# A change to a kernel

A Trainium2 kernel in Tile. Each change is traced through the code before it is run; then its result is given, and at the end why.

## The inputs

From the reference program:

~~~python
D_MODEL = 1024
BATCH = 1
SEQ = 256
DEPTH = 1
GRID_W = 64
CTX_LEN = 256
EPS = 1e-6
S5_WIDTH = D_MODEL // 2
S5_GROUP = 16
S5_GROUPS = S5_WIDTH // S5_GROUP
S5_STATE = 64
GDN_HEADS = 4
GDN_DK = 128
GDN_DV = 128
GDN_QK = GDN_HEADS * GDN_DK
GDN_V = GDN_HEADS * GDN_DV
GDN_CONV_CH = 2 * GDN_QK + GDN_V
CONV_K = 5
CHUNK = 64
N_EXPERTS = 32
TOP_K = 4
D_EXPERT = D_MODEL
SWIGLU_LIMIT = 7.0
SWIGLU_ALPHA = 1.702
N_BRANCH = 2
IN_SPLITS = (S5_WIDTH, GDN_CONV_CH, GDN_V, 2 * GDN_HEADS, 2 * GDN_HEADS, N_BRANCH * D_MODEL)
IN_COLS = sum(IN_SPLITS)
kernel_name = "hybrid_s5_gdn_moe_prefix_dit_block"
_first_inputs = setup_inputs
_narrow_inputs = setup_inputs
~~~

The reference program's inputs, by name, type and shape:

~~~text
x: float32 [1, 256, 1024]
c: float32 [1, 1024]
ctx: float32 [1, 256, 1024]
c_ctx: float32 [1024]
w_mod: float32 [1, 1024, 6144]
b_mod: float32 [1, 6144]
norm1: float32 [1, 1024]
w_in: float32 [1, 1024, 4624]
s5_lam_re: float32 [1, 2, 32, 64]
s5_lam_im: float32 [1, 2, 32, 64]
s5_log_step: float32 [1, 2, 32]
s5_b_re: float32 [1, 2, 32, 64, 16]
s5_b_im: float32 [1, 2, 32, 64, 16]
s5_c_re: float32 [1, 2, 32, 16, 64]
s5_c_im: float32 [1, 2, 32, 16, 64]
s5_d: float32 [1, 512]
s5_w_glu: float32 [1, 512, 512]
s5_b_glu: float32 [1, 512]
gdn_conv: float32 [1, 5, 1536]
gdn_a_log: float32 [1, 2, 4]
gdn_dt_bias: float32 [1, 2, 4]
gdn_norm: float32 [1, 128]
w_branch_a: float32 [1, 512, 1024]
w_branch_b: float32 [1, 512, 1024]
w_out: float32 [1, 1024, 1024]
norm2: float32 [1, 1024]
w_router: float32 [1, 1024, 32]
b_router: float32 [1, 32]
w_gate_up: float32 [1, 32, 1024, 2048]
b_gate_up: float32 [1, 32, 2048]
w_down: float32 [1, 32, 1024, 1024]
b_down: float32 [1, 32, 1024]
norm_f: float32 [1024]
~~~

## The kernel

This version passes the check below. Parts that the changes do not touch are left out, as marked.

~~~python
import math
from contextlib import ExitStack, contextmanager
import concourse.bass as bass
import concourse.tile as tile
from concourse import mybir
F32 = mybir.dt.float32
F32R = mybir.dt.float32r
I32 = mybir.dt.int32
U32 = mybir.dt.uint32
AF = mybir.ActivationFunctionType
OP = mybir.AluOpType
PSUM = bass.MemoryType.PSUM
DRAM = bass.MemoryType.DRAM
D = 1024
# ... lines 15 to 18 left out
def dram(ap, off, dims):
    return bass.AP(tensor=ap.tensor, offset=ap.offset + off, ap=dims)
class Kern:
    def __init__(self, tc, I, out):
        self.tc, self.nc, self.I, self.out = tc, tc.nc, I, out
# ... lines 24 to 26 left out
            self.con = es.enter_context(tc.tile_pool(name="con", bufs=1))
            self.dr = es.enter_context(tc.tile_pool(name="dr", bufs=1, space=DRAM))
            self.ps = es.enter_context(tc.tile_pool(name="ps", bufs=2, space=PSUM))
            self.consts()
            self.wk = es.enter_context(tc.tile_pool(name="wk", bufs=1))
# ... lines 32 to 34 left out
    TAGS = dict(s1=(1024, 2), s5=(512, 4), p5=(512, 3), g1=(1024, 2), g5=(512, 3), c2=(256, 4), rw=(544, 2), cs=(4, 3),
                sg=(256, 1), sd=(128, 1), kq=(1024, 1))
    REGS = ("H0", "H1", "R0", "R1", "R2", "R3", "U", "XC", "XL", "V", "Q", "PA", "PB", "GA", "K")
    def w(self, shape, name, tag=None, dt=F32):
        if tag is None:
            return self.con.tile(list(shape), dt, name=name)
        size, bufs = self.TAGS[tag]
        n = 1
        for x in shape[1:]:
            n *= x
        assert n <= size, (name, n)
        return self.wk.tile(list(shape), dt, name=name, tag=tag, bufs=bufs)
    def r(self, reg, name):
        assert reg in self.REGS
        return self.wk.tile([128, 2048], F32, name=name, tag="r" + reg, bufs=1)
    LD = 5
    def ld(self, name, dt=F32):
        return self.wk.tile([128, 2048], dt, name=name, tag="ld", bufs=self.LD)
    def pt(self, tag, name="ps"):
        return self.ps.tile([128, 512], F32, name=name, tag=tag, bufs=2)
# ... lines 55 to 68 left out
    def tt(self, out, a, b, op, eng=None):
        (eng or self.nc.vector).tensor_tensor(out, a, b, op=op)
    def act(self, out, in_, func, **kw):
        self.nc.scalar.activation(out, in_, func, **kw)
    def consts(self):
        nc, con, I = self.nc, self.con, self.I
# ... lines 75 to 87 left out
            nc.gpsimd.affine_select(self.st[s], self.ones[s, :64], pattern=[[-sg, 64]], compare_op=OP.is_gt,
                                    fill=0.0, base=0, channel_multiplier=sg)
        self.up = con.tile([128, 128], F32, name="up")
        nc.gpsimd.affine_select(self.up, self.ones, pattern=[[1, 128]], compare_op=OP.is_gt,
                                fill=0.0, base=0, channel_multiplier=-1)
        self.eye = con.tile([128, 16], F32, name="eye")
        nc.vector.tensor_copy(self.eye, self.ident[:, 0:16])
        for cg in range(1, 4):
# ... lines 96 to 109 stand in the diff
        self.tr(p[:, :128], rows, self.ident)
        nc.vector.tensor_copy(self.cols[:, r0:r0 + r], p[:, :r])
    VECS = [("c", 8), ("c_ctx", 8), ("norm1", 8), ("gdn_conv", 60), ("gdn_norm", 1)]
# ... lines 113 to 121 stand in the diff
    def front(self):
# ... lines 123 to 137 stand in the diff
        for x in self.ORDER.split():
            n, _, times = x.partition("*")
            n, _, pr = n.partition("@")
            for _ in range(int(times or 1)):
                p0 = tc.cur_priority
                if pr:
                    tc.cur_priority = p0 + int(pr)
                self.rank = tc.cur_priority
                if n in step:
                    next(step[n])()
                else:
                    getattr(self, n)()
                if pr:
                    tc.cur_priority = p0
        self.rank = None
        assert not any([list(x) for x in step.values()])
# ... lines 154 to 163 stand in the diff
        nc.gpsimd.memset(self.sc, 0.0)
        c0 = self.col["c"]
# ... lines 166 to 172 stand in the diff
                    ps.append(self.pt("o"))
                if (j, b) == ((0, 0) if nb == 1 else (4, 1)):
                    bm = self.w([128, 512], "modrow", tag)
                    nc.gpsimd.memset(bm, 0.0)
                    for x in range(2):
# ... lines 178 to 184 stand in the diff
                    self.mm(p[32 * q:32 * q + 32], self.sc[:, j, 1 - b:33 - b], t[:, 512 * q:512 * q + 512],
                            start=(j == 0 and b == 0), stop=last, tile_position=(0, 32 * q))
                if last:
                    self.modrow = bm
                    self.tt(bm, bm, p, OP.add)
                    if nb == 2:
                        self.modd = self.dr.tile([2, 4, 512], F32, name="modd")
                        for x in range(2):
# ... lines 193 to 203 stand in the diff
            self.tr(p[:, 128 * b:128 * b + 128], self.modrow[:, 128 * b:128 * b + 128], self.ident)
        v = p.rearrange("p (b q r) -> p q b r", q=4, r=32)
        self.hsh = self.con.tile([128, 2, 8], F32, name="hsh")
        self.ha = self.con.tile([128, 2, 8], F32, name="ha")
        n1 = self.col["norm1"]
        for wh in range(2):
            nc.vector.tensor_copy(self.hsh[:, wh].rearrange("p (q b) -> p q b", b=4), v[:, 0:2, :, wh])
            nc.vector.scalar_tensor_tensor(
# ... lines 212 to 216 left out
    def modvecs(self):
        nc = self.nc
        v = [[self.w([128, 512], nm, tag) for _ in range(2)]
             for nm, tag in (("gt1", "s5"), ("sh2", "s5"), ("a2", "p5"), ("n2", "g5"))]
        for h in range(2):
            for i in range(3):
                nc.scalar.dma_start(v[i][h], dram(self.modd, i * D + 512 * h, [[0, 128], [1, 512]]))
            nc.scalar.dma_start(v[3][h], dram(self.I["norm2"], 512 * h, [[0, 128], [1, 512]]))
            nc.vector.scalar_tensor_tensor(v[2][h], v[2][h], 1.0, v[3][h], op0=OP.add, op1=OP.mult)
        self.gt1, self.sh2, self.a2 = v[:3]
    def load_x(self):
# ... lines 228 to 236 stand in the diff
        for t, a, b, off in ((0, 0, 128, 64), (1, 0, 64, 192), (1, 64, 128, 0)):
            x, v = dram(ap, off * D, [[D, b - a], [1, D]]), tile(t, a, b)
            eng.dma_start(v, x) if load else eng.dma_start(x, v)
    def load_h(self):
# ... lines 241 to 247 stand in the diff
        rs = self.w([128, 4], "rs")
        self.rstd(rs, ss, 1.0 / D)
# ... lines 250 to 257 stand in the diff
        for j in range(8):
            p = self.pt("pg"[j % 2])
            for t in range(4):
                self.tr(p[:, 128 * t:128 * t + 128], xn[t // 2][:, t % 2, 128 * j:128 * j + 128],
# ... lines 262 to 267 stand in the diff
                for s, w in ((C, 1), (L, 0)):
                    a, b = self.ha[:, w, j:j + 1], self.hsh[:, w, j:j + 1]
                    self.act(hhj[:, s].bitcast(F32R), x[:, s], AF.Identity, scale=a, bias=b)
# ... lines 271 to 279 stand in the diff
            v, u = (x[i].rearrange("p (j t) -> p j t", j=4) for x in (h, hi))
            self.act(v[:, :, :256].bitcast(F32R), u[:, :, 256:], AF.Copy)
        self.hx2 = self.hl
    def rstd(self, out, ss, scale):
        G = self.nc.gpsimd
        G.tensor_scalar(out, ss, scale, EPS, op0=OP.mult, op1=OP.add)
        self.tt(out, out, self.mhalf[:, :out.shape[-1]], OP.pow, G)
    def rs2(self, out, ss):
        self.nc.vector.scalar_tensor_tensor(out, ss[:, 0:1], EPS, ss[:, 1:2], op0=OP.add, op1=OP.add)
        self.tt(out, out, self.mhalf[:, :1], OP.pow, self.nc.gpsimd)
# ... lines 290 to 305 stand in the diff
        self.tt(outr, outr, tmp, OP.subtract, eng)
        self.tt(outi, ar, bi, OP.mult, eng)
        self.tt(tmp, ai, br, OP.mult, eng)
        self.tt(outi, outi, tmp, OP.add, eng)
    def s5_prep(self):
        nc, wk = self.nc, self.wk
        V = nc.vector
        L = self.L
        k_ = [0]
        def new():
            k_[0] += 1
            return L[:, k_[0] - 1]
# ... lines 318 to 325 left out
        V.tensor_scalar(k, k, 12582912.0, None, op0=OP.add)
# ... lines 327 to 353 left out
        PW = self.r("R3", "PW")[:, :576].rearrange("p (c s g) -> p c s g", c=2, s=9)
        tmp = self.w([128, 4, 32], "pwt", "c2")
# ... lines 356 to 359 left out
        for n in (1, 2, 4):
            x = slice(1, 1 + n)
            o = slice(1 + n, 1 + 2 * n)
            br = PW[:, 0, n:n + 1].to_broadcast([128, n, 32])
            bi = PW[:, 1, n:n + 1].to_broadcast([128, n, 32])
            self.cmul(PW[:, 0, o], PW[:, 1, o], PW[:, 0, x], PW[:, 1, x], br, bi, tmp[:, :n])
# ... lines 366 to 380 left out
        self.cmul(self.BB[:, :, 0], self.BB[:, :, 1], self.raw[:, 0], self.raw[:, 1], frb, fib,
                  self.w([128, 32, 16], "bbt", "s5"))
        self.PD = PD
    def s5_C(self):
        nc = self.nc
        CC = [self.w([128, 32, 16], "CC", "s5") for _ in range(3)]
        for t, i, x in zip(CC, (2, 2, 3), (1.0, -1.0, -1.0)):
            self.act(t, self.raw[:, i], AF.Copy, scale=x)
        self.CC, self.R = CC, {}
# ... lines 390 to 396 stand in the diff
        CC = self.CC
        s0 = 0 if d == 0 else 1
        rr, ri = (self.r(x, f"R{d}") for x in reg)
        vr = rr.rearrange("p (g j c) -> p g j c", g=16, j=8)
        vi = ri.rearrange("p (g j c) -> p g j c", g=16, j=8)
        for hb in range(4):
            t4 = self.w([128, 4, 8, 16], "rtmp", "g5")
            eng = self.eng(self.ENG_R, 4 * d + hb)
            h = slice(4 * hb, 4 * hb + 4)
            gh = slice(16 * d + 4 * hb, 16 * d + 4 * hb + 4)
            self.tt(vr[:, h], self.bc(CC[0][:, gh]), self.pw(d, 0, s0, hb), OP.mult, eng)
            self.tt(t4, self.bc(CC[2][:, gh]), self.pw(d, 1, s0, hb), OP.mult, eng)
            self.tt(vr[:, h], vr[:, h], t4, OP.add, eng)
            self.tt(vi[:, h], self.bc(CC[2][:, gh]), self.pw(d, 0, s0, hb), OP.mult, eng)
            self.tt(t4, self.bc(CC[1][:, gh]), self.pw(d, 1, s0, hb), OP.mult, eng)
            self.tt(vi[:, h], vi[:, h], t4, OP.add, eng)
        self.R[d, 0] = rr.rearrange("p (g k) -> p g k", g=16)
# ... lines 414 to 420 stand in the diff
        for cg in range(4):
            gm = (cg % 2) * 2 + cg // 2
            nc.sync.dma_start(dsk[32 * cg:32 * cg + 16], dram(self.I["s5_d"], gm * 16, [[1, 16], [64, 8]]),
                              allow_slow_non_contiguous=True)
        kd = self.dr.tile([32, 4, 8, 240], F32, name="kd")
        for b in range(2):
            for d in range(2):
                q = self.pt("s")
# ... lines 429 to 439 left out
                k0 = KS[b][:, :, 112:128]
                if d == 0:
                    self.act(KS[b][:, :, 112:240], qv, AF.Copy)
# ... lines 443 to 446 left out
                else:
                    self.act(KS[b][:, :, 0:112], qv[:, :, 0:112], AF.Copy)
                    self.tt(k0, k0, qv[:, :, 112:128], OP.add)
            nc.scalar.dma_start(kd[:, :, 4 * b:4 * b + 4].rearrange("h c s k -> c h (s k)"), KS[b].rearrange("p s k -> p (s k)"))
# ... lines 451 to 456 left out
    def s5_P(self, d):
        nc = self.nc
        s0 = 1 if d == 0 else 0
        dst = [self.r(x, f"P{d}").rearrange("p (g n) -> p g n", g=16) for x in (("PA", "PB") if d == 0 else ("R2", "V"))]
        for hb in range(4):
            gh = slice(16 * d + 4 * hb, 16 * d + 4 * hb + 4)
            v = [self.w([128, 4, 8, 16], f"pt{i}", "s5") for i in range(3)]
            self.cmul(v[0], v[1], self.bc(self.BB[:, gh, 0]), self.bc(self.BB[:, gh, 1]),
                      self.pw(d, 0, s0, hb), self.pw(d, 1, s0, hb), v[2], self.eng(self.ENG_P, 4 * d + hb))
            for c in range(2):
                q = self.pt("s")
                for i in range(4):
                    self.tr(q[:, 128 * i:128 * i + 128], v[c][:, i].rearrange("p j c -> p (j c)"),
                                        self.ident)
                self.act(dst[c][:, 4 * hb:4 * hb + 4], q.rearrange("p (g n) -> p g n", g=4), AF.Copy)
# ... lines 472 to 479 stand in the diff
    def split(self, hi, lo, x):
        self.act(hi, x, AF.Copy)
# ... lines 482 to 489 stand in the diff
        left = {n: iter([c + x // 2 if x % 2 == 0 else None for x in range(b)]) for n, (c, b) in self.W_IN.items()}
        for x in self.ORDER.split():
            n, _, times = x.partition("*")
            n = n.partition("@")[0]
            for _ in range(int(times or 1)):
                for c in [next(left[n], None)] if n in left else []:
                    if c is not None:
                        yield c
    def win_load(self):
        c = next(self.wins, None)
        if c is not None:
            t = self.ld("win")
            self.nc.sync.dma_start(t, dram(self.I["w_in"], c * 128 * 2048, [[2048, 128], [1, 2048]]))
            self.winq.append((c, t.rearrange("p (x j c) -> p x j c", x=2, j=8)))
        return c is not None
    def win(self, n, b):
# ... lines 506 to 510 left out
        w = self.ld("wsp", F32R).rearrange("p (x j c) -> p x j c", x=2, j=8)
# ... lines 512 to 514 left out
    def three(self, w, out):
        wh, wl = w
        prod = [(a[j], b[j]) for js in (range(4), range(4, 8)) for a, b in ((wh, self.hh), (wl, self.hh), (wh, self.hl))
                for j in js]
        for i, (a, b) in enumerate(prod):
# ... lines 520 to 533 left out
    def proj_u(self):
# ... lines 535 to 537 left out
        def step(b):
            if b == 0:
                ut.append(self.r("XL", "ut").rearrange("p (b j c) -> p b j c", b=4, j=8))
            if b < 4:
                p = self.proj_cm("u", b)
                self.act(ut[0][:, b], p.rearrange("p (c j) -> p j c", j=8), AF.Copy)
                nc.scalar.dma_start(us[b], ut[0][:, b])
                return
            self.U = self.r("U", "U").rearrange("p (g c) -> p g c", g=32)
            for j in range(8):
# ... lines 548 to 556 stand in the diff
            for q in range(4):
                j = 2 * q + i
                self.mm(p[32 * q:32 * q + 32], w[:, j], h[j].bitcast(F32), start=(n == 0), stop=(n == 3),
                        tile_position=(0, 32 * q))
        self.baT = self.w([128, 512], "baT", "g5")
        self.act(self.baT, p, AF.Copy)
    def conv(self, nm, c0, dst, h):
        nc = self.nc
        cw = self.col["gdn_conv"]
        rows = slice(4, 8) if nm == "q" else slice(0, 8)
        nr = rows.stop - rows.start
        rt = self.raws[h % 2]
        if nm == "q":
            a, b = (x.rearrange("p (r t) -> p r t", t=64) for x in self.proj_lat("q", h))
            self.act(rt[:, rows, 2:66], a, AF.Copy)
            self.tt(rt[:, rows, 2:66], rt[:, rows, 2:66], b, OP.add)
        else:
            pv = self.proj_cm(nm, h).rearrange("p (r t) -> p r t", t=64)
            self.act(rt[:, rows, 2:66], pv, AF.Copy)
# ... lines 576 to 578 left out
        acc = self.w([128, 8, 64], "cacc", "p5")
        for k in range(5):
            sc = self.cols[:, cw + k * 12 + blk:cw + k * 12 + blk + 1]
            if k == 0:
                self.act(acc[:, rows], rt[:, rows, 0:64], AF.Copy, scale=sc)
            else:
                nc.vector.scalar_tensor_tensor(acc[:, rows], rt[:, rows, k:k + 64], sc, acc[:, rows],
                                               op0=OP.mult, op1=OP.add)
        th = self.w([128, 8, 64], "cth", "p5")
        self.act(th[:, rows], acc[:, rows], AF.Tanh, scale=0.5)
        nc.vector.scalar_tensor_tensor(dst[h].rearrange("p (r t) -> p r t", t=64), th[:, rows], 1.0,
                                       acc[:, rows], op0=OP.add, op1=OP.mult)
    def l2(self, nm, dst, n):
        nt = n // 128
        pc = self.pt("g")
        for h in range(4):
            sq = self.w([128, 512], "sq", "p5")
# ... lines 596 to 598 left out
        rn = self.w([128, 16], "rn" + nm)[:, :4 * nt]
        self.nc.vector.tensor_scalar(rn, pc[:, :4 * nt], 4 * EPS, None, op0=OP.add)
        self.tt(rn, rn, self.mhalf[:, :4 * nt], OP.pow, self.nc.gpsimd)
        for h in range(4):
# ... lines 603 to 606 left out
            if nm == "q":
# ... lines 608 to 610 left out
    def proj_k(self):
        self.raws = [self.w([128, 8, 68], f"raw{i}", "rw") for i in range(2)]
        for t in self.raws:
            self.nc.gpsimd.memset(t, 0.0)
        def step(h):
            if h == 0:
                k = self.r("K", "kT")
# ... lines 618 to 620 left out
    def l2k(self):
        self.l2("k", self.kT, 512)
    def l2q(self):
# ... lines 624 to 638 left out
    def gate(self):
        def step(h):
            x, y = self.proj_lat("gate", h)
            gx, th = (self.w([128, 256], n, "p5") for n in ("gx", "gth"))
# ... lines 643 to 647 left out
    def br(self):
        self.gs, self.gsr = [], []
        def step(b):
            if b % 8 == 0:
                g = self.r(("PA", "PB")[b // 8], "gs").rearrange("p (b t) -> p b t", b=8)
                self.gsr.append(g)
                self.gs += [g[:, i] for i in range(8)]
            x, y = self.proj_lat("br", b)
# ... lines 656 to 659 left out
    def branch_a(self):
        nc, I = self.nc, self.I
        wa = []
        def step(b):
            if b == 0:
                for x in ("H0", "H1"):
                    t = self.r(x, "wa")
                    wa.extend([t[:, :D], t[:, D:]])
                for q in range(4):
                    gm = (q % 2) * 2 + q // 2
                    nc.sync.dma_start(wa[q], dram(I["w_branch_a"], gm * 16 * D, [[64 * D, 8], [D, 16], [1, D]]))
# ... lines 671 to 676 left out
    def s5_in0(self):
        self.s5_in(0, self.P[0])
    def s5_in1(self):
        self.s5_in(1, self.P[1])
    def s5_in(self, d, P):
        if d == 0:
            self.XC = self.r("Q", "XC").rearrange("p (s d c g) -> p s d c g", d=2, c=2, g=16)
            self.XL = self.r("XL", "XL").rearrange("p (s d c g) -> p s d c g", d=2, c=2, g=16)
        XC, XL = self.XC, self.XL
        for c in range(2):
            for hb in range(2):
                p = self.pt("s")
                for s in range(8):
                    g2 = 8 * hb + s
                    for par in range(2):
                        self.mm(p[64 * par:64 * par + 64, 64 * s:64 * s + 64],
                                P[c][:, g2, 64 * par:64 * par + 64], self.U[:, 2 * g2 + par],
# ... lines 694 to 697 left out
                if d == 0:
                    self.act(XL[:, 1:32, d, c, g], pv[:, 32:63], AF.Copy)
                    self.act(XL[:, 0:1, d, c, g], pv[:, 63:64], AF.Copy)
                else:
                    self.act(XL[:, 0:31, d, c, g], pv[:, 33:64], AF.Copy)
                    self.act(XL[:, 31:32, d, c, g], pv[:, 32:33], AF.Copy)
    def s5_scan(self):
        nc, wk = self.nc, self.wk
        XC, XL = self.XC, self.XL
# ... lines 707 to 728 left out
        ENG[0].tensor_copy(XL[:, 24, 0], XC[:, 31, 0])
        ENG[1].tensor_copy(XL[:, 23, 1], XC[:, 0, 1])
    def s5_steps(self):
        G = self.nc.gpsimd
        XL = self.XL
        A8 = self.A8.rearrange("p c n (d g) -> p c n d g", d=2)
        u1, u2 = (self.w([128, 2, 2, 16], f"scu{i}") for i in range(2))
        def at(s0, s1):
            s0, s1 = (s0 - 8) % 32, (s1 - 8) % 32
            v = XL[:, 0]
# ... lines 739 to 750 left out
    def s5_out(self):
        nc, wk, I = self.nc, self.wk, self.I
        z = self.w([128, 8, 8, 16], "z", "s1")
        for b in range(2):
            p = self.pt("s")
            for sl in range(4):
                slot = 4 * b + sl
                for cg in range(4):
                    g = 4 * slot + (cg % 2) * 2 + cg // 2
                    o = p[32 * cg:32 * cg + 32, 128 * sl:128 * sl + 128]
                    self.mm(o, self.U[:, g, 32:64], self.T[cg // 2][:, 8 * (cg % 2) + slot],
                            start=(sl == 0), stop=False, skip_group_check=True, tile_position=(0, 32 * cg))
            for sl in range(4):
                slot = 4 * b + sl
                for d in range(2):
                    for c in range(2):
                        for cg in range(4):
# ... lines 768 to 770 left out
                            self.mm(o, self.XL[r, :, d, c, g2], self.R[d, c][r, g2],
# ... lines 772 to 775 left out
    def s5_glu(self):
        nc, I, z = self.nc, self.I, self.z
# ... lines 778 to 785 left out
        wg = self.ld("wglu").rearrange("p (q c) -> p q c", q=4)
        wg = [wg[:, q] for q in range(4)]
        bg = self.w([128, 4], "bg")
        for q in range(4):
            gm = (q % 2) * 2 + q // 2
            nc.sync.dma_start(wg[q], dram(I["s5_w_glu"], gm * 16 * 512, [[64 * 512, 8], [512, 16], [1, 512]]))
            nc.sync.dma_start(bg[:, q:q + 1], dram(I["s5_b_glu"], gm * 16, [[64, 8], [1, 16], [1, 1]]),
# ... lines 793 to 805 left out
        for hf in range(2):
            p = self.pt("p")
            for q2 in range(2):
                for t in range(2):
                    self.tr(p[:, 256 * q2 + 128 * t:256 * q2 + 128 * t + 128],
                                        gl[t][:, 2 * hf + q2].rearrange("p s c -> p (s c)"), self.ident)
            for q2 in range(2):
                q = 2 * hf + q2
# ... lines 814 to 816 left out
    def gdn_e(self):
        nc, wk, I = self.nc, self.wk, self.I
        V = nc.vector
# ... lines 820 to 833 left out
        for d in range(2):
# ... lines 835 to 837 left out
            nc.sync.dma_start(al[s, 0], dram(I["gdn_a_log"], 4 * d, [[0, 64], [1, 4]]))
            nc.sync.dma_start(al[s, 1], dram(I["gdn_dt_bias"], 4 * d, [[0, 64], [1, 4]]))
        V.tensor_scalar(beta, braw, -87.0, None, op0=OP.max)
        self.act(beta, beta, AF.Exp, scale=-1.0)
        V.tensor_scalar(beta, beta, 1.0, None, op0=OP.add)
# ... lines 843 to 851 left out
        V.tensor_scalar(t2, t1, 2.0, None, op0=OP.add)
# ... lines 853 to 858 left out
        V.scalar_tensor_tensor(t3, t3, 1.0, t1, op0=OP.add, op1=OP.mult)
        V.tensor_scalar(t0, t0, 0.0, None, op0=OP.max)
        V.scalar_tensor_tensor(t0, t3, 2.0, t0, op0=OP.mult, op1=OP.add)
# ... lines 862 to 877 left out
        A = self.r("R3", "A").rearrange("p (x j) -> p x j", j=64)
        stb = self.st[:, None, :].to_broadcast([128, 8, 64])
        for h in range(4):
            G = self.eng(self.ENG_E, h)
# ... lines 882 to 893 left out
    def gdn_a(self):
        nc, V, A = self.nc, self.nc.vector, self.gd[0]
# ... lines 896 to 906 left out
        for d in range(2):
            for b in range(2):
                s = slice(64 * d + 32 * b, 64 * d + 32 * b + 32)
                c = slice(32 * b, 32 * b + 32)
                src = A[s, :, c]
                if d == 1:
                    V.transpose(At[s], src)
                    src = At[s]
                nc.scalar.dma_start(ad[d, b].rearrange("x i j -> i x j"), src)
        M = self.w([128, 32, 32], "M", "g1")
# ... lines 917 to 924 stand in the diff
            self.tt(tv, M[:, j + 1:, j:j + 1].to_broadcast([128, ni, ncol]),
                    Y[:, j:j + 1, :ncol].to_broadcast([128, ni, ncol]), OP.mult)
            self.tt(Y[:, j + 1:, :ncol], Y[:, j + 1:, :ncol], tv, OP.subtract)
        yd = self.dr.tile([2, 2, 32, 32, 32], F32, name="yd")
        nc.scalar.dma_start(yd.rearrange("d b x i j -> (d b x) i j"), Y)
        self.yd = yd
    def gdn_b0(self):
        nc = self.nc
        V, G = nc.vector, nc.gpsimd
        A, beta, g, eg, ekd, beg, dl = self.gd
        V.tensor_scalar(beta, beta, 0.5, None, op0=OP.mult)
        self.vb = vb = [self.r(x, "vb").rearrange("p (x h v) -> p x h v", x=4, h=4) for x in ("R2", "XC")]
        self.kd = kd = [self.r(x, "kd").rearrange("p (x v) -> p x v", v=128) for x in ("XL", "U")]
        self.nW = kb = [self.r(x, "nW").rearrange("p (x v) -> p x v", v=128) for x in ("R0", "R1")]
        def tokmaj(src, h, x0, tag):
            p = self.pt(tag)
            for i in range(4):
                a, b = (64 * self.seat(x) for x in (x0 + i, (x0 + i + 1) % 8))
                o = slice(128 * i, 128 * i + 128)
                if b == a + 64:
                    self.tr(p[:, o], src[h][:, a:a + 128], self.ident)
                else:
                    self.mm(p[:64, o], src[h][:, a:a + 64], self.ident, start=True, stop=True)
                    self.mm(p[64:, o], src[h][:, b:b + 64], self.ident, start=True, stop=True)
            return p.rearrange("p (x v) -> p x v", v=128)
        for h in range(4):
            for xh in range(2):
                x0, hx = 4 * xh, slice(8 * (h % 2) + 4 * xh, 8 * (h % 2) + 4 * xh + 4)
# ... lines 953 to 955 left out
                self.tt(kb[h // 2][:, hx], p, sc4(beg), OP.mult)
                self.tt(kd[h // 2][:, hx], p, sc4(ekd), OP.mult)
# ... lines 958 to 964 left out
        for hb in range(2):
            D = self.w([128, 2, 4, 64], "D", "g5")
            W = self.w([128, 2, 4, 64], "W2", "g5")
            for d in range(2):
                e = lat(eg, d, hb)
                for a, b in ((slice(0, 3), slice(1, 4)), (slice(3, 4), slice(0, 1))):
                    self.tt(D[H[d], :, a], e[:, :, b], self.ident[H[d], None, None, H[d]].to_broadcast([64, 2, b.stop - b.start, 64]),
                            OP.mult, G)
                self.tt(W[H[d]], lat(g, d, hb), bc(self.le[H[d]]), OP.mult, G)
            for d in range(2):
                p = self.pt("g")
                self.mm(p, self.ones[H[d]], flat(D[H[d]]), start=True, stop=True)
# ... lines 977 to 992 left out
    def gdn_b1(self):
        nc = self.nc
        V, G = nc.vector, nc.gpsimd
# ... lines 996 to 1004 left out
        Y = (Yt, Yb)
        M1 = [self.w([128, 16, 32], "M1", "s5") for _ in range(2)]
        LH = ((slice(0, 32), slice(32, 64)), (slice(96, 128), slice(64, 96)))
        for grp in range(2):
            p = self.pt("g")
            for d, (rl, rh) in enumerate(LH):
                for x in range(16):
                    hc = 16 * grp + x
                    self.mm(p[rl, 32 * x:32 * x + 32], A[rh, hc, 32 * d:32 * d + 32], Y[d][rh, hc], start=True, stop=True)
            for d, (rl, rh) in enumerate(LH):
# ... lines 1015 to 1021 stand in the diff
            p = self.pt("g")
            for d, (rl, rh) in enumerate(LH):
                G.memset(X[rh, :, rl], 0.0)
                for x in range(16):
                    self.mm(p[rl, 32 * x:32 * x + 32], Y[1 - d][rl, 16 * grp + x], M1[grp][rl, x], start=True, stop=True)
                self.act(X[rl, :, rh], p[rl].rearrange("p (x j) -> p x j", j=32), AF.Copy)
                for r in (rl, rh):
                    V.tensor_copy(X[r, :, r], Y[d][r, 16 * grp:16 * grp + 16])
        slot = lambda h, x: XB[h // 2][:, 8 * (h % 2) + x]
# ... lines 1031 to 1045 left out
        tc, nc, V = self.tc, self.nc, self.nc.vector
# ... lines 1047 to 1102 left out
    def gdn_norm(self, t, po):
        nc, V = self.nc, self.nc.vector
        ss = self.w([128, 4], f"oss{t}")
        rs = self.w([128, 4], f"ors{t}")
        jk = self.w([128, 128], "ojk", "p5")
# ... lines 1108 to 1110 left out
        on = self.w([128, 4, 128], "on", "g5")
# ... lines 1112 to 1118 left out
    def branch_b(self):
        self.wb = wb = [t[:, x:x + D] for t in (self.r("GA", "wb"), self.r("R3", "wb")) for x in (0, D)]
        for q in range(4):
            self.nc.sync.dma_start(wb[q], dram(self.I["w_branch_b"], q * 128 * D, [[D, 128], [1, D]]))
    def branch_b_half(self, t):
        V, ts = self.nc.vector, slice(128 * t, 128 * t + 128)
# ... lines 1125 to 1133 left out
    def merge(self):
        nc, wk, I = self.nc, self.wk, self.I
        V = nc.vector
# ... lines 1137 to 1141 left out
        for j in range(0, 8, 2):
            t = self.ld(f"wo{j}").rearrange("p (j c) -> p j c", j=2)
            nc.sync.dma_start(t, dram(I["w_out"], j * 128 * D, [[D, 128], [128 * D, 2], [1, D]]))
# ... lines 1145 to 1147 left out
        xt = [self.w([128, D], "xt2", "s1") for t in range(2)]
        self.rows(nc.scalar, lambda t, a, b: xt[t][a:b], I["x"], True)
        self.modvecs()
        self.x1 = self.r("H0", "x1").rearrange("p (a d) -> p a d", a=2)
        self.h2 = self.r("H1", "h2").rearrange("p (a d) -> p a d", a=2)
        ss = self.w([128, 2, 2], "ss2")
        rs = self.w([128, 2], "rs2")
        junk = self.w([128, 512], "junk2", "g5")
        half = [slice(512 * hf, 512 * hf + 512) for hf in range(2)]
        ps = [[self.pt(tag) for _ in range(2)] for tag in "gp"]
        self.route_prep()
        for t, js in self.WOUT:
            for hf in range(2):
                for j in js:
                    self.mm(ps[t][hf], mT[j][:, 128 * t:128 * t + 128], wo[j][:, 512 * hf:512 * hf + 512],
                            start=(j == 0), stop=(j == 7))
        x1T = self.r("PB", "x1T").rearrange("p (j t) -> p j t", j=8)
        pl = self.pt("s")
        self.lg = self.w([128, 2, NE], "lg", "c2")
        for t in range(2):
            for hf, c in enumerate(half):
                V.scalar_tensor_tensor(self.x1[:, t, c], ps[t][hf], 0.5, self.gt1[hf], op0=OP.mult, op1=OP.mult)
                self.tt(self.x1[:, t, c], self.x1[:, t, c], xt[t][:, c], OP.add)
                self.act(junk, self.x1[:, t, c], AF.Square, scale=1.0 / 32, accum_out=ss[:, t, hf:hf + 1])
                p = self.pt("o")
                js = slice(4 * hf, 4 * hf + 4)
                for x in range(4):
                    self.tr(p[:, 128 * x:128 * x + 128], self.x1[:, t, 512 * hf + 128 * x:512 * hf + 128 * x + 128], self.ident)
                self.act(x1T[:, js, 128 * t:128 * t + 128], p.rearrange("p (j t) -> p j t", j=4), AF.Copy)
                for j in range(4 * hf, 4 * hf + 4):
# ... lines 1178 to 1180 left out
            for hf, c in enumerate(half):
                self.tt(self.h2[:, t, c], self.x1[:, t, c], self.a2[hf], OP.mult, (2 * t + hf) in self.HPOOL and nc.gpsimd or None)
                V.scalar_tensor_tensor(self.h2[:, t, c], self.h2[:, t, c], rs[:, t:t + 1], self.sh2[hf], op0=OP.mult, op1=OP.add)
    def route_prep(self):
        nc, I, V = self.nc, self.I, self.nc.vector
        rows = self.w([128, 128], "rrows", "c2")
        nc.gpsimd.memset(rows, 0.0)
        nc.scalar.dma_start(rows[:16], dram(self.modd, D, [[128, 16], [1, 128]]))
        nc.scalar.dma_start(rows[16:24], dram(I["norm2"], 0, [[128, 8], [1, 128]]))
        wr = self.w([128, 8, NE], "wr", "c2")
        nc.scalar.dma_start(wr, dram(I["w_router"], 0, [[NE, 128], [128 * NE, 8], [1, NE]]))
        self.lc = self.w([128, NE], "lc")
        nc.scalar.dma_start(self.lc, dram(I["b_router"], 0, [[0, 128], [1, NE]]))
        p = self.pt("s")
        self.tr(p[:, :128], rows, self.ident)
# ... lines 1196 to 1198 left out
        self.wra = self.w([128, 8, NE], "wra", "c2")
# ... lines 1200 to 1204 left out
    WREG = ("K", "XL", "XC", "R2", "U", "R0", "R1", "V", "Q", "R3", "GA") + ("ld",) * 5 + ("PA", "s1", "PB")
# ... lines 1206 to 1210 left out
    def moe_stream(self):
        I = self.I
        self.nw, self.wq = 0, []
        gu = lambda e, j: dram(I["w_gate_up"], (e * D + j * 128) * 2048, [[2048, 128], [1, 2048]])
        dn = lambda e, f: dram(I["w_down"], (e * D + 512 * (f // 2) + 2 * (f % 2)) * D, [[4 * D, 128], [1, 2 * D]])
        src = [gu(0, j) for j in range(8)]
        n = self.AHEAD
        for e in range(NE):
            a = [gu(e + 1, j) for j in range(8)] if e + 1 < NE else []
            src += a[:n] + [dn(e, f) for f in range(4)] + a[n:]
        self.wsrc = iter(src)
    def wtile(self):
        rg = self.WREG[self.nw % len(self.WREG)]
        self.nw += 1
        if rg == "s1":
            return [self.w([128, D], "w", rg) for _ in range(2)]
        return [self.ld("w") if rg == "ld" else self.r(rg, "w")]
    def wload(self, src):
        w = self.wtile()
        if len(w) == 1:
            if self.nw == 12 * NE:
                for f in range(2):
                    self.nc.sync.dma_start(w[0][:, f * D:f * D + D], src[:, f * D:f * D + D])
            else:
                self.nc.sync.dma_start(w[0] if len(src.shape) == 2 else w[0].rearrange("p (f c) -> p f c", f=2), src)
            return lambda i: w[0][:, 512 * i:512 * i + 512]
        for h in range(2):
            self.nc.sync.dma_start(w[h], src[:, 1024 * h:1024 * h + 1024] if len(src.shape) == 2 else src[:, h])
# ... lines 1239 to 1245 left out
    def moe(self):
        tc, nc, I = self.tc, self.nc, self.I
        V = nc.vector
# ... lines 1249 to 1255 left out
        bt = [self.w([128, n], nm, "g1", F32R) for n, nm in ((1024, "bias"), (576, "biad"))]
        bias = [bt[0][:, :512], bt[0][:, 512:], bt[1][:, :512]]
        for i, (nm, r) in enumerate((("b_gate_up", 0), ("b_gate_up", 64), ("b_down", 0))):
            t = self.w([128, 512], "braw", "s5")
            for h in range(2):
                nc.scalar.dma_start(t[64 * h:64 * h + 64], dram(I[nm], 512 * r, [[512, 64], [1, 512]]))
# ... lines 1262 to 1266 left out
        for h in range(2):
            nc.scalar.dma_start(self.gt2[64 * h:64 * h + 64], dram(self.modd, 3 * D + 512 * h, [[0, 64], [1, 512]]))
# ... lines 1269 to 1282 left out
        oh, wo = (self.w([128, 2, 4, NE], n, "c2") for n in ("ohk", "ohw"))
        ek = lambda x: x.rearrange("p t k e -> p t e k")
        for t in range(2):
# ... lines 1286 to 1290 left out
            V.tensor_reduce(msk[:, t], ek(oh)[:, t], op=OP.add, axis=mybir.AxisListType.X)
# ... lines 1292 to 1299 left out
        V.tensor_reduce(es_, ew, op=OP.add, axis=mybir.AxisListType.X)
        V.reciprocal(es_, es_)
        self.tt(ew, ew, es_[:, :, None].to_broadcast([128, 2, 4]), OP.mult)
        for t in range(2):
            self.tt(wo[:, t], oh[:, t], ew[:, t, :, None].to_broadcast([128, 4, NE]), OP.mult)
            V.tensor_reduce(cmb[:, t], ek(wo)[:, t], op=OP.add, axis=mybir.AxisListType.X)
# ... lines 1306 to 1310 left out
        def expert(e):
            keep = None
            if e == NE - 1:
                left = (12 * NE - 1 - self.WREG.index("GA")) % len(self.WREG)
                while self.nw < 12 * NE - left:
                    self.moe_load()
                keep = self.r("GA", "keep")
                self.nf = self.r("R3", "nf")
                nc.scalar.dma_start(self.nf[:, :D], dram(I["norm_f"], 0, [[0, 128], [1, D]]))
# ... lines 1320 to 1346 left out
        for t in (1, 0):
# ... lines 1348 to 1351 left out
            for h in range(2):
                c = slice(512 * h, 512 * h + 512)
                V.scalar_tensor_tensor(y[:, t, c], y[:, t, c], rs[:, t:t + 1], self.nf[:, c], op0=OP.mult, op1=OP.mult)
                for a, b, r in (((0, 128, 64),), ((0, 64, 192), (64, 128, 0)))[t]:
                    (nc.sync, nc.scalar)[h].dma_start(dram(self.out, r * D + 512 * h, [[D, b - a], [1, 512]]), y[a:b, t, c])
    def gather(self, x, pos, cw, io64, keep=None, first=False):
        nc = self.nc
        oh = self.w([128, 2, 2, CAP], "oh", "c2")
# ... lines 1360 to 1362 left out
        xT = self.w([128, 8, CAP], "xT", "p5")
# ... lines 1364 to 1391 left out
        ST = self.w([128, 256], "ST", "c2", F32R) if keep is None else keep[:, :256].bitcast(F32R)
# ... lines 1393 to 1398 left out
    def overflow(self, pos, cmb, cnt, io64):
        tc, nc, I = self.tc, self.nc, self.I
        V = nc.vector
        assert not self.wq
        self.WREG = [r for r in self.WREG if r not in ("GA", "R3")]
# ... lines 1404 to 1407 left out
        V.tensor_reduce(cm, cnt[0:1], op=OP.max, axis=mybir.AxisListType.X)
        V.tensor_copy(cmi, cm)
        most = nc.values_load(cmi, min_val=0, max_val=256)
        with tc.If(most > CAP):
# ... lines 1412 to 1414 left out
            pc = self.w([128, NE, 4], "pc", "c2")
# ... lines 1416 to 1419 left out
            row = self.w([4, 4 * CAP], "row", "c2")
            V.tensor_copy(row.rearrange("p (n s) -> p n s", s=CAP), self.ident[:4, :4, None].to_broadcast([4, 4, CAP]))
            with tc.For_i(0, NE, 1) as e:
# ... lines 1423 to 1425 left out
                for b in range(1, 256 // CAP):
                    with tc.If(ce > CAP * b):
                        pe = self.w([128, 4], "pe", "c2")
                        nc.sync.dma_start(pe, pcd[bass.ds(e, 1)].rearrange("o p k -> (o p) k"))
                        V.tensor_scalar(pe[:, 0:2], pe[:, 0:2], float(-CAP * b), None, op0=OP.add)
                        brow = self.w([4, 512], "brow", "p5")
# ... lines 1432 to 1444 left out
class Expert:
# ... lines 1446 to 1461 left out
    def swiglu(self):
        k, V, pz = self.k, self.k.nc.vector, self.pz
        gt = k.w([128, 512], "gt", "s5")
        sg = k.w([128, 512], "sgm2", "p5")
        self.ut = ut = k.w([128, 512], "ut2", "s5")
        V.tensor_scalar(gt, pz[0], 7.0, None, op0=OP.min)
        k.act(sg, gt, AF.Sigmoid, scale=1.702)
        V.tensor_scalar(ut, pz[1], 7.0, -7.0, op0=OP.min, op1=OP.max)
        V.scalar_tensor_tensor(ut, ut, 1.0, gt, op0=OP.add, op1=OP.mult)
        k.tt(ut, ut, sg, OP.mult)
    def down(self):
# ... lines 1473 to 1481 left out
        for fb in range(4):
            w = self.wdn(fb)
            for f2 in range(2):
                hf, x = fb // 2, 2 * (fb % 2) + f2
                for dh, r in enumerate(self.HALF):
                    k.mm(pd[r], aT[:, x, 64 * hf:64 * hf + 64], w(2 * f2 + dh), start=False, stop=(fb == 3 and f2 == 1))
    def weigh(self):
        k, V = self.k, self.k.nc.vector
        od = k.w([128, 512], "od", "s5")
        V.scalar_tensor_tensor(od, self.pd, self.cs, k.gt2, op0=OP.mult, op1=OP.mult)
# ... lines 1492 to 1497 left out
    def scatter(self):
        k = self.k
        oh, ol = self.od
        for t in (1, 0):
            ps = [k.pt("s"), k.pt("s")]
            for o, last in ((oh, False), (ol, True)):
                for dh, r in enumerate(self.HALF):
# ... lines 1505 to 1508 left out
_INS = ['x', 'c', 'ctx', 'c_ctx', 'w_mod', 'b_mod', 'norm1', 'w_in', 's5_lam_re', 's5_lam_im', 's5_log_step',
        's5_b_re', 's5_b_im', 's5_c_re', 's5_c_im', 's5_d', 's5_w_glu', 's5_b_glu', 'gdn_conv', 'gdn_a_log',
# ... lines 1511 to 1516 left out
LAYOUT = dict(
    w_in=lay_w_in,
    s5_lam_re=lambda np, a: a.reshape(32, 128).T,
    s5_lam_im=lambda np, a: a.reshape(32, 128).T,
    s5_log_step=lambda np, a: a.reshape(32, 2).T,
    s5_b_re=lambda np, a: a.reshape(32, 128, 16).transpose(1, 0, 2),
    s5_b_im=lambda np, a: a.reshape(32, 128, 16).transpose(1, 0, 2),
    s5_c_re=lambda np, a: a.reshape(32, 2, 16, 64).transpose(1, 3, 0, 2).reshape(128, 32, 16),
    s5_c_im=lambda np, a: a.reshape(32, 2, 16, 64).transpose(1, 3, 0, 2).reshape(128, 32, 16),
# ... lines 1526 to 1542 left out
~~~

## The check

Each version is built for the chip and then run in the instruction-level simulator with its race detector on. The run must end, and the outputs must be finite and agree with the reference within bounds. A version can fail by a data race, a semaphore race, a deadlock, NaN or inf, wrong values, a read of memory that it has not written, or a refusal by the build. The simulator fills memory that was never written with NaN and refuses most reads of bytes that still belong to an earlier tile. Tile gives a tile its slot at its first write; tiles of one tag take their slots in the order in which the code first writes them, while other ready work may be reordered; a deadlock over slots is found when the kernel is built.

## Change 1, to the kernel above

~~~diff
--- before.py
+++ after.py
@@ -96,14 +96,14 @@
             self.tt(self.eye, self.eye, self.ident[:, 32 * cg:32 * cg + 16], OP.add)
         self.mhalf = con.tile([128, 16], F32, name="mhalf")
         nc.gpsimd.memset(self.mhalf, -0.5)
-    def smalls(self, src):
+    def smalls(self, src, eng):
         nc, I = self.nc, self.I
         rows = self.w([128, 128], "rows", "s5")
         nc.gpsimd.memset(rows, 0.0)
         r0 = sum(k for n, k in self.VECS[:self.VECS.index(src[0])])
         r = 0
         for n, k in src:
-            nc.sync.dma_start(rows[r:r + k], dram(I[n], 0, [[128, k], [1, 128]]))
+            eng.dma_start(rows[r:r + k], dram(I[n], 0, [[128, k], [1, 128]]))
             self.col[n] = r0 + r
             r += k
         p = self.pt("p")
@@ -113,9 +113,9 @@
     def smalls0(self):
         self.col = {}
         self.cols = self.con.tile([128, 128], F32, name="cols")
-        self.smalls(self.VECS[:2])
+        self.smalls(self.VECS[:2], self.nc.sync)
     def smalls1(self):
-        self.smalls(self.VECS[2:])
+        self.smalls(self.VECS[2:], self.nc.scalar)
         r = self.col["gdn_norm"]
         self.gnh = self.w([128, 1], "gnh")
         self.nc.vector.tensor_scalar(self.gnh, self.cols[:, r:r + 1], 0.5, None, op0=OP.mult)
@@ -123,15 +123,21 @@
         tc, nc = self.tc, self.nc
         self.smalls0()
         self.load_x()
-        self.load_h()
+        self.s5_load()
+        self.smalls1()
         self.mod1()
         self.wins, self.winq, self.pair = self.win_order(), [], {}
+        self.ba_load()
         for _ in range(self.WIN0):
             self.win_load()
-        self.s5_loadc()
+        self.load_h()
+        self.mod1_end()
         self.modulate()
         self.s5_prep()
-        self.P = [self.s5_P(0), self.s5_P(1)]
+        self.s5_C()
+        self.P = [None, self.s5_P(1)]
+        self.P[0] = self.s5_P(0)
+        self.s5_R0()
         step = dict(
             k=self.proj_k(), u=self.proj_u(), v=self.proj_v(), q=self.proj_q(), gate=self.gate(),
             mod=self.mod2(), br=self.br(), ba=self.branch_a())
@@ -154,10 +160,10 @@
         self.gdn_scan()
         tc.cur_priority += 5000
         self.merge()
-    ENG_P, ENG_R, ENG_E = "GVGGVVVV", "GGGGGGGG", "VVGV"
-    ORDER = """proj_ba u*5 mod*2 gdn_e k mod k mod k mod k mod s5_C s5_in0 s5_in1 s5_R0 s5_scan l2k gdn_a
-        v mod v mod v mod v mod lat_only s5_steps s5_R1 q mod q mod q mod q mod l2q s5_K s5_T mod*2 gate*4
-        br@3000*8 s5_out gdn_b0 br@3000*8 gdn_b1 s5_glu@500 ba@500*8"""
+    ENG_P, ENG_R, ENG_E = "GVGVVGVV", "GGGGGGGG", "VVVV"
+    ORDER = """proj_ba u*5 mod*2 gdn_e k mod k mod k mod k mod s5_in0 s5_in1 s5_scan l2k gdn_a s5_R1 s5_steps
+        v mod v mod v mod v mod lat_only s5_K s5_T q mod q mod q mod q mod l2q mod*2 s5_out gdn_b0
+        gate@1000*4 br@3000*16 gdn_b1 s5_glu@500 ba@500*8"""
     def mod1(self):
         nc, I, wk = self.nc, self.I, self.wk
         self.sc = self.con.tile([128, 8, 34], F32, name="sc")
@@ -166,7 +172,7 @@
         self.act(self.sc[:, :, 1], self.cols[:, c0:c0 + 8], AF.Silu)
         self.act(self.sc[:, :, 2], self.cols[:, c0 + 8:c0 + 16], AF.Silu)
         w = I["w_mod"]
-        def run(cb, nb, tag):
+        def run(cb, nb, tag, regs=()):
             ps = []
             def step(j, b):
                 if not ps:
@@ -178,7 +184,7 @@
                         nc.scalar.dma_start(bm[x::32], dram(I["b_mod"], cb + 2048 * (x if nb == 2 else 0), [[512, 4], [1, 512]]))
                     ps.append(bm)
                 p, bm = ps[0], ps[-1]
-                t = self.ld("wm")
+                t = self.r(regs[j], "wm") if j < len(regs) else self.ld("wm")
                 nc.sync.dma_start(t, dram(w, j * 128 * 6144 + cb + b * 2048, [[6144, 128], [1, 2048]]))
                 last = j == 7 and b == nb - 1
                 for q in range(4):
@@ -193,11 +199,10 @@
                             nc.scalar.dma_start(self.modd[x], bm[x::32])
             return (lambda j=j, b=b: step(j, b) for b in range(nb) for j in range(8))
         self.mod_run = run
-        for j, f in enumerate(run(0, 1, "p5")):
+        for f in run(0, 1, "p5", ("R0", "R1", "H0", "H1", "GA")):
             f()
-            if j == self.S5L:
-                self.s5_load()
-                self.smalls1()
+    def mod1_end(self):
+        nc = self.nc
         nc.gpsimd.memset(self.sc[:, :, 2], 0.0)
         p = self.pt("o")
         for b in range(4):
@@ -228,9 +233,9 @@
         nc, I = self.nc, self.I
         self.xt = self.r("V", "xt").rearrange("p (a d) -> p a d", a=2)
         self.ct = self.r("K", "ct").rearrange("p (a d) -> p a d", a=2)
-        self.rows(nc.sync, lambda t, a, b: self.xt[a:b, t], I["x"], True)
+        self.rows(nc.scalar, lambda t, a, b: self.xt[a:b, t], I["x"], True)
         for a in range(2):
-            nc.sync.dma_start(self.ct[:, a], dram(I["ctx"], 128 * D * a, [[D, 128], [1, D]]))
+            nc.scalar.dma_start(self.ct[:, a], dram(I["ctx"], 128 * D * a, [[D, 128], [1, D]]))
     def seat(self, c):
         return c if c < 4 else 4 + (c - 5) % 4
     def rows(self, eng, tile, ap, load):
@@ -241,7 +246,7 @@
         nc, I = self.nc, self.I
         ct = self.ct
         ss = self.w([128, 4], "ss")
-        junk = self.r("H0", "junk")[:, :D]
+        junk = self.r("XL", "junk")[:, :D]
         src = [ct[:, 0], ct[:, 1], self.xt[:, 0], self.xt[:, 1]]
         for t in range(4):
             self.act(junk, src[t], AF.Square, accum_out=ss[:, t:t + 1])
@@ -250,8 +255,6 @@
         xn = [self.r(n, "xn").rearrange("p (a d) -> p a d", a=2) for n in ("U", "XC")]
         for t in range(4):
             nc.vector.tensor_scalar(xn[t // 2][:, t % 2], src[t], rs[:, t:t + 1], None, op0=OP.mult)
-        h = [self.r("H0", "h0"), self.r("H1", "h1")]
-        hi = [self.r("R0", "hh0"), self.r("R1", "hh1")]
         part = lambda t, j: t[j // 4].rearrange("p (j t) -> p j t", j=4)[:, j % 4]
         C, L = slice(0, 256), slice(256, 512)
         raw = [self.r("PA", "hraw0"), self.r("PB", "hraw1")]
@@ -262,6 +265,11 @@
                                     self.ident)
             self.act(part(raw, j), p, AF.Copy)
         def modulate():
+            h = [self.r("H0", "h0"), self.r("H1", "h1")]
+            hi = [self.r("R0", "hh0"), self.r("R1", "hh1")]
+            self.hx = h, hi
+            self.hl = [part(h, j).bitcast(F32R) for j in range(8)]
+            self.hh = [part(hi, j).bitcast(F32R) for j in range(8)]
             for j in range(8):
                 x, hj, hhj = part(raw, j), part(h, j).bitcast(F32R), part(hi, j)
                 f = self.w([128, 512], "hfull", "p5")
@@ -271,9 +279,6 @@
                     (nc.gpsimd if [j, w] in self.HMP else nc.vector).tensor_scalar(f[:, s], x[:, s], a, b, op0=OP.mult, op1=OP.add)
                 self.tt(hj, f, hhj, OP.subtract, nc.gpsimd if j in self.HSP else None)
         self.modulate = modulate
-        self.hx = h, hi
-        self.hl = [part(h, j).bitcast(F32R) for j in range(8)]
-        self.hh = [part(hi, j).bitcast(F32R) for j in range(8)]
     def lat_only(self):
         h, hi = self.hx
         for i in range(2):
@@ -290,16 +295,13 @@
     def s5_load(self):
         nc, I, wk = self.nc, self.I, self.wk
         self.L = self.r("R2", "L")[:, :768].rearrange("p (a b) -> p a b", b=32)
-        nc.sync.dma_start(self.L[:, 0], dram(I["s5_lam_re"], 0, [[32, 128], [1, 32]]))
-        nc.sync.dma_start(self.L[:, 1], dram(I["s5_lam_im"], 0, [[32, 128], [1, 32]]))
+        nc.scalar.dma_start(self.L[:, 0], dram(I["s5_lam_re"], 0, [[32, 128], [1, 32]]))
+        nc.scalar.dma_start(self.L[:, 1], dram(I["s5_lam_im"], 0, [[32, 128], [1, 32]]))
         for a in range(2):
-            nc.sync.dma_start(self.L[64 * a:64 * a + 64, 2], dram(I["s5_log_step"], 32 * a, [[0, 64], [1, 32]]))
+            nc.scalar.dma_start(self.L[64 * a:64 * a + 64, 2], dram(I["s5_log_step"], 32 * a, [[0, 64], [1, 32]]))
         self.raw = self.r("Q", "s5raw").rearrange("p (i x c) -> p i x c", i=4, c=16)
-        for i, nm in enumerate(("s5_b_re", "s5_b_im")):
-            nc.sync.dma_start(self.raw[:, i], dram(I[nm], 0, [[512, 128], [1, 512]]))
-    def s5_loadc(self):
-        for i, nm in enumerate(("s5_c_re", "s5_c_im")):
-            self.nc.sync.dma_start(self.raw[:, 2 + i], dram(self.I[nm], 0, [[512, 128], [1, 512]]))
+        for i, nm in enumerate(("s5_b_re", "s5_b_im", "s5_c_re", "s5_c_im")):
+            nc.scalar.dma_start(self.raw[:, i], dram(I[nm], 0, [[512, 128], [1, 512]]))
     def cmul(self, outr, outi, ar, ai, br, bi, tmp, eng=None):
         self.tt(outr, ar, br, OP.mult, eng)
         self.tt(tmp, ai, bi, OP.mult, eng)
@@ -390,7 +392,7 @@
     def s5_R0(self):
         self.s5_R(0, ("XC", "GA"))
     def s5_R1(self):
-        self.s5_R(1, ("R0", "R1"))
+        self.s5_R(1, ("PB", "R2"))
     def eng(self, who, i):
         return self.nc.vector if who[i] == "V" else self.nc.gpsimd
     def s5_R(self, d, reg):
@@ -414,7 +416,7 @@
         self.R[d, 1] = ri.rearrange("p (g k) -> p g k", g=16)
     def s5_K(self):
         nc, V = self.nc, self.nc.vector
-        KS = self.r("PB", "KS")
+        KS = self.r("R0", "KS")
         KS = [KS[:, 960 * b:960 * b + 960].rearrange("p (s k) -> p s k", s=4) for b in range(2)]
         dsk = self.w([128, 8], "dsk")
         V.memset(dsk, 0.0)
@@ -472,8 +474,8 @@
         return dst
     def s5_T(self):
         nc, kd = self.nc, self.kd_dram
-        self.T = [self.r(x, "T").rearrange("p (g k) -> p g k", g=16) for x in ("PB", "R2")]
-        for hf, eng in ((0, nc.sync), (1, nc.scalar)):
+        self.T = [self.r(x, "T").rearrange("p (g k) -> p g k", g=16) for x in ("R0", "R1")]
+        for hf, eng in ((0, nc.scalar), (1, nc.scalar)):
             for j in range(8):
                 eng.dma_start(self.T[hf][16 * (7 - j):16 * (7 - j) + 16],
                               dram(kd, 3840 * hf + 16 * (7 - j), [[7680, 16], [240, 16], [1, 128]]))
@@ -482,8 +484,7 @@
         self.tt(lo, x, hi.bitcast(F32), OP.subtract)
     W_IN = dict(u=(0, 4), q=(2, 4), k=(4, 4), v=(6, 4), gate=(8, 4), br=(10, 16))
     LOOK = 1
-    S5L = 1
-    WIN0 = 0
+    WIN0 = 2
     HMP = [[2, 0]]
     HSP = [0, 1, 2, 5, 7]
     def win_order(self):
@@ -548,9 +549,11 @@
                 jj = 7 - j
                 nc.scalar.dma_start(self.U[16 * jj:16 * jj + 16], dram(us, j * 64, [[512, 16], [8192, 32], [1, 64]]))
         return (lambda b=b: step(b) for b in range(5))
+    def ba_load(self):
+        w = self.wba = self.w([128, 8, 32], "wba", "c2")
+        self.nc.sync.dma_start(w.rearrange("p j c -> p (j c)"), dram(self.I["w_in"], 18 * 128 * 2048, [[256, 128], [1, 256]]))
     def proj_ba(self):
-        w = self.w([128, 8, 32], "wba", "c2")
-        self.nc.sync.dma_start(w.rearrange("p j c -> p (j c)"), dram(self.I["w_in"], 18 * 128 * 2048, [[256, 128], [1, 256]]))
+        w = self.wba
         p = self.pt("p")
         prod = [(h, i) for h in (self.hh, self.hl) for i in range(2)]
         for n, (h, i) in enumerate(prod):
@@ -917,8 +920,8 @@
         nc.scalar.dma_start(M, ad.rearrange("d b x i j -> (d b x) i j"))
         Y = self.w([128, 32, 32], "Y", "g1")
         tm = self.w([128, 256], "fst", "c2")
-        nc.gpsimd.memset(Y, 0.0)
-        nc.gpsimd.memset(Y.rearrange("p i j -> p (i j)")[:, ::33], 1.0)
+        V.memset(Y, 0.0)
+        V.memset(Y.rearrange("p i j -> p (i j)")[:, ::33], 1.0)
         for j in range(31):
             ni, ncol = 31 - j, j + 1
             tv = tm[:, :ni * ncol].rearrange("p (i c) -> p i c", c=ncol)
@@ -1015,7 +1018,7 @@
                 self.act(M1[grp][rl], p[rl].rearrange("p (x j) -> p x j", j=32), AF.Copy, scale=-1.0)
         XB = []
         for grp in range(2):
-            X = self.r(("GA", "R3")[grp], "XB").rearrange("p (x i) -> p x i", i=128)
+            X = self.r(("GA", "K")[grp], "XB").rearrange("p (x i) -> p x i", i=128)
             XB.append(X)
             G.memset(X[:64, :, 64:], 0.0)
             G.memset(X[64:, :, :64], 0.0)
~~~

### Trace

Step 1. The hunks, in the diff's order.
- `smalls` takes an engine; `rows` (tag s5) is now loaded from `nc.sync` or `nc.scalar`.
- `front` is reordered. `s5_load`, `smalls1`, `mod1` and `ba_load` come before two `win_load` calls, then `load_h`, `mod1_end`, `modulate`, `s5_prep`, `s5_C`, `s5_P(1)`, `s5_P(0)`, `s5_R0`.
- `ENG_P`, `ENG_E` and `ORDER` change: `s5_C` and `s5_R0` leave `ORDER`, and `s5_R1` moves after `gdn_a`.
- `mod1`: the first five `wm` tiles use rR0, rR1, rH0, rH1, rGA, and the other three use `ld`. `mod1_end` is split off.
- `load_x` moves to the scalar queue.
- `load_h`: `junk` moves to rXL, and the h/hi tiles are created inside `modulate`.
- `s5_load` takes in the C loads. R1 goes to (PB, R2), KS to R0, T to R0 and R1.
- `proj_ba` splits into `ba_load` and use. The `Y` memsets move to VectorE. XB goes to GA and K.

Step 2. `smalls`. `eng.dma_start(rows[r:r + k], ...)` gets `self.nc.sync` or `self.nc.scalar`; both are legal DMA issuers in the Trainium skill's DMA engines page. `self.col` is created in `smalls0`, before `smalls1`. Row offsets come from `VECS` and not from call order, so they hold. `mod1` reads `self.col["c"]` after that. This part closes.

Step 3. `mod1`. With `regs` of length 5, j=0 takes rR0, j=4 takes rGA, and j=5, 6, 7 take `ld`. With `LD = 5`, three `ld` tiles plus two `win_load` tiles make exactly five. All the `wm` tiles are read by matmuls inside `mod1`, so they are released whatever follows. `self.r` asserts membership in `REGS`, and all five names are there. `win_load` needs `self.wins`, which is set before it. Only `run(0, 1, ...)` passes `regs`, so the default `()` makes every other call take `ld`. `mod1_end` now sets its own `nc`; the printed part of the old tail uses `self.sc`, `self.modrow` and `self.hsh`, all attributes. `nc.gpsimd.memset(self.sc[:, :, 2], 0.0)` writes after the matmuls on `sc` in program order, and Tile tracks that.

Step 4. `load_h` and `modulate`. Is `self.hx` or `self.hh` read before `modulate` sets it? `modulate` runs in `front` before the `ORDER` loop. The readers printed are `lat_only`, `three` and `proj_ba`, all reached from `ORDER`. `raw` is filled in `load_h`, and `part`, `C`, `L` are closure names bound there. `self.ha` is written in `mod1_end`, before `modulate`. H0 holds `wm` and then `h0`, in code order, with the `wm` reads done. XL holds `junk`, then later `ut`. This closes.

Step 5. Which tiles does the moved `s5_C` hold, and for how long? The code is
`CC = [self.w([128, 32, 16], "CC", "s5") for _ in range(3)]`, each written by `self.act(t, self.raw[:, i], AF.Copy, scale=x)`. The inputs `raw[:, 2]` and `raw[:, 3]` are loaded by the new `s5_load` loop, so the data exists. The tag is `s5=(512, 4)`, four slots. Three CC tiles of 32*16 = 512 elements occupy three of them.

The readers of CC are in `s5_R`: `self.bc(CC[0][:, gh])`, `self.bc(CC[2][:, gh])` and `self.bc(CC[1][:, gh])`. `s5_R` with d=0 runs at the end of the front setup (`self.s5_R0()`); with d=1 it runs in `ORDER`, after `gdn_a`. A tile is released only after all its accessors, so all three CC slots stay taken until `s5_R1` has read them.

Step 6. What needs s5 slots in between? Right after `s5_C` comes `self.P = [None, self.s5_P(1)]`. In `s5_P`, per hb:
`v = [self.w([128, 4, 8, 16], f"pt{i}", "s5") for i in range(3)]`, 4*8*16 = 512 elements each, under the same tag.
First trip, d=1, hb=0: `cmul(v[0], v[1], ..., v[2], eng)` runs
`self.tt(outr, ar, br, OP.mult, eng)`, which first-writes v[0] and takes the fourth slot, provided the earlier s5 tiles (`rows`, `bbt`) are finished with. Its second line, `self.tt(tmp, ai, bi, OP.mult, eng)`, first-writes v[2] and asks for a fifth live slot. The third, `tt(outr, outr, tmp, ...)`, reads v[0] again, so v[0] cannot be released before v[2] exists. v[1] (outi) would be a sixth if v[0] were still held. At least five live tiles are needed against four slots.

Did the old order avoid this? There `self.P = [self.s5_P(0), self.s5_P(1)]` ran with no CC alive, three of four slots, and `s5_C` came later from `ORDER`. The diff does not touch `TAGS`, `s5_C`'s tag or `s5_P`'s tag.

Step 7. Can reordering of ready work free a CC slot? That needs every CC read done, including `s5_R1`. `s5_R(1, ("PB", "R2"))` writes `rr = self.r("PB", "R1")` and R2. Tag rPB has one slot. Its tiles in code order are `hraw1`, the second tile of `s5_P(0)` (`("PA", "PB")`), then R1's. Tag rR2 goes `L`, the first tile of `s5_P(1)` (`("R2", "V")`), then R1's. Tiles of one tag are first written in code order, so R1's tile in R2 has to follow `s5_P(1)`'s tile there. That tile is first written by `self.act(dst[c][:, 4 * hb:4 * hb + 4], q...)`, from transposes of `v[c]`, the values waiting for s5 slots. It is also released only after `s5_in1` has read P.

The chain is: v[2] waits for a CC slot; CC waits for `s5_R1`; `s5_R1` waits for rR2 and rPB; those wait for `s5_P` and its readers; `s5_P` waits for v[2]. Priorities cannot break it. `s5_R0` alone might run early, since it uses XC and GA, but it releases no CC tile because `s5_R1` reads all three as well.

Step 8. Could left-out lines change this? `w` is printed whole: size check, then `self.wk.tile(..., tag=tag, bufs=bufs)`. `TAGS` is printed whole. The omitted helpers `bc` and `pw` could at most add readers. Nothing unseen is needed for the cycle.

Step 9. The remaining places, briefly. `wba` holds one of four c2 slots from `ba_load` to `proj_ba`; `pwt` in `s5_prep` is another, and both fit as far as printed. KS in R0 follows `hh0`, and T in R0 and R1 follows KS and `hh1`. By then `lat_only` has run, but `q`, `gate` and `br` projections still follow, and whether they read R0/R1 depends on `hx2 = self.hl` and on unprinted `proj_lat` lines. `V.memset(Y, 0.0)` is legal on VectorE in SBUF. XB in K comes after `l2k` and `gdn_b0`, while late readers of kT are partly left out. T on one scalar queue is ordered behind the `kd` write by Tile's dependency. None of these comes before step 6.

Step 10. Weighing. The s5 tag needs five live tiles where it has four, on every schedule, and the blocked work is what would free the slots. A stale read of CC is the lesser alternative, since Tile waits for releases and does not overwrite. The forecast is a slot deadlock found at the build, at the first `cmul` of `s5_P(1)`.

Verdict before the run: it deadlocks (chance of passing: 4 in 100).

### Result

The version deadlocked.

~~~text
DeadlockException: Deadlock detected!
Tile pt2_425 (needed by I-427, InstTensorTensor from kernel.py::70) is waiting for a slot of tag 's5' of pool 'wk' (bufs=4); all of that tag's slots are held by CC_415, CC_416, CC_417, pt0_423.
Tile XB_3250 (needed by I-3251, InstMemset from kernel.py::1023) is waiting for a slot of tag 'rGA' of pool 'wk' (bufs=1); all of that tag's slots are held by R0_594.
Tile XB_3294 (needed by I-3295, InstMemset from kernel.py::1023) is waiting for a slot of tag 'rK' of pool 'wk' (bufs=1); all of that tag's slots are held by kT_903.
Tile rtmp_1540 (needed by I-1542, InstTensorTensor from kernel.py::70) is waiting for a slot of tag 'g5' of pool 'wk' (bufs=3); all of that tag's slots are held by rtmp_1519, rtmp_1526, rtmp_1533.
Tile cth_1763 (needed by I-1764, InstActivation from kernel.py::72) is waiting for a slot of tag 'p5' of pool 'wk' (bufs=3); all of that tag's slots are held by cacc_1709, cacc_1757, cth_1715.
Tile dd_1987 (needed by I-1988, InstTensorTensor from kernel.py::70) is waiting for a slot of tag 'dd' (without tag= or offset=, a tile's tag is its name) of pool 'con' (bufs=1); all of that tag's slots are held by dd_1914.
Tile ps_2125 (needed by I-2133, InstMatmult from kernel.py::58) is waiting for a slot of tag 'p' of pool 'ps' (bufs=2); all of that tag's slots are held by ps_2045, ps_2086.
Tile wsp_2670 (needed by I-2671, InstActivation from kernel.py::72) is waiting for a slot of tag 'ld' of pool 'wk' (bufs=5); all of that tag's slots are held by win_2126, win_2640, wsp_2128, wsp_2171, wsp_2642.
If the tiles on a line above must be live at the same time, raise bufs= for their tag or give some of them another tag.
  line 1542, in kernel: with tile.TileContext(nc, schedule_with_timeline_sim=True) as tc:
~~~

## Trying a fix

Steps 5 to 7 found this fault: CC_415, CC_416, CC_417 and pt0_423 hold tag s5's four slots while pt2_425 waits. The repair creates CC after both `s5_P` calls but before `s5_R0`, with `s5_C` still in `front`.

~~~diff
--- before.py
+++ after.py
@@ -135,7 +135,7 @@
         self.modulate()
         self.s5_prep()
-        self.s5_C()
         self.P = [None, self.s5_P(1)]
         self.P[0] = self.s5_P(0)
+        self.s5_C()
         self.s5_R0()
         step = dict(
~~~

Each `s5_P` trip again finds four slots for three tiles, and CC follows once they are released. CC then leaves one s5 slot until `s5_R1`. The new risk is `gdn_e`, which now lies in that span: two live s5 tiles in its left-out lines would deadlock. Late readers of kT could likewise block XB in rK. The printed order of R2, PB, R0 and R1 closes, so passing is likelier than not. Chance of passing: 72 in 100.

The patched version passed the check.

The run bears out that creating `CC` after both `s5_P` calls clears the deadlock, and that the risks the forecast named, `gdn_e` (a guess at left-out lines) and late readers of kT, cause no deadlock. The patch cures the fault; the patched version was not run on a chip. It gives up copying `CC` before `s5_P`'s tiles. A larger `bufs` for `s5` is another place, if space allows. No run tested the other hunks alone.

## Why change 1 failed

The rule is in the check's text: tiles of one tag get their slots at their first write, in the order of the code. A slot then stays held until every access to its tile is done. In the earlier kernel `s5_C` stood in `ORDER`, after both `s5_P` calls, so the `pt` tiles took their slots before `CC` did, and none of them waited for a slot of `CC`. Change 1 reversed that order.

On a chip. The build stops while the instructions are being ordered, so no program exists and nothing reaches a chip.

The trace in hindsight. Steps 5 to 7 decided it, and they hold. The last sentence of step 9 is false for `wba` and `pwt`: `ba_load` and `s5_prep` stand before `s5_C` and `s5_P` in `front`. Step 9 left open the reuse of R0 and R1 by `KS` and `T`, and `XB` in `K`, resting on left-out `proj_lat` lines and unprinted kT readers. The patched version keeps all of these, so its pass settles them for the check.

To carry over. When a call that creates long-lived tiles is moved earlier, count for its tag those tiles up to their last reader plus the most tiles that any one call now in between holds live at once. Also check whether that last reader waits on the blocked work.
